# A change to a kernel

A Trainium2 kernel in raw Bass. Each change is traced through the code before it is run; then its result is given, and at the end why.

## The inputs

From the reference program:

~~~python
D_MODEL = 1024
BATCH = 1
SEQ = 256
DEPTH = 2
CHUNK = 64
Q_BLOCK = 128
NORM_EPS = 1e-6
RWKV_HEADS = 8
RWKV_HEAD_DIM = 64
RWKV_WIDTH = RWKV_HEADS * RWKV_HEAD_DIM
DECAY_LORA = 64
ICLR_LORA = 64
GATE_LORA = 128
DECAY_SCALE = math.exp(-0.5)
LNX_EPS = 64e-5
MLA_HEADS = 8
Q_LORA = 384
KV_LORA = 256
QK_NOPE = 64
QK_ROPE = 32
V_HEAD = 64
ROPE_THETA = 10000.0
D_FF = 2816
N_EXPERTS = 8
TOP_K = 2
D_FF_EXPERT = 3584
N_DENSE = (DEPTH + 1) // 2
N_MOE = DEPTH // 2
SHIFT_SIZES = (RWKV_WIDTH, RWKV_WIDTH, RWKV_WIDTH, DECAY_LORA, ICLR_LORA, GATE_LORA)
REST_SIZES = (Q_LORA, KV_LORA, QK_ROPE, D_MODEL, D_MODEL)
SHIFT_WIDTH = sum(SHIFT_SIZES)
IN_WIDTH = SHIFT_WIDTH + sum(REST_SIZES)
HEAD_DIM = 64
A_HEADS = 8
IDX_HEADS = 4
IDX_DIM = 64
TOPK_MAX = 256
B_HEADS = 4
B_VDIM = 2 * HEAD_DIM
D_A = A_HEADS * HEAD_DIM
D_B = B_HEADS * B_VDIM
FFN_HIDDEN = -(-8 * D_MODEL // (3 * 256)) * 256
EPS = 1e-6
DENSE_Q_BLOCK = 128
SPARSE_Q_BLOCK = 32
POS_OFFSET_MAX = 4096
def setup_inputs(seed=0):
    out = dict(first_inputs(seed))
    for name, value in second_inputs(seed + 1).items():
        if name != "x":
            out[name + "_2"] = value
    return out
def setup_inputs(seed=0):
    import zlib
    import numpy as np
    out = dict(_drawn_inputs(seed))
    spreads = {}
    factors = {'a0': 3.275,
     'k_k': 4.222,
     'lnx_g': 3.534,
     'lnx_b': 4.752,
     'q_norm': 7.506,
     'kv_norm': 3.501,
     'router_b': 3.096,
     'a_q_norm_2': 8.0,
     'a_k_norm_2': 8.0,
     'idx_k_norm_2': 3.684,
     'b_q_norm_2': 4.416,
     'b_k_norm_2': 4.991,
     'b_subln_2': 3.488}
    for name, (base, spread) in spreads.items():
        noise = np.random.default_rng([zlib.crc32(name.encode()), seed]).standard_normal(out[name].shape)
        drawn = base * np.exp(spread * noise) if base else spread * noise
        out[name] = __import__('jax').numpy.asarray(drawn.astype(out[name].dtype))
    for name, factor in factors.items():
        out[name] = (out[name] * factor).astype(out[name].dtype)
    return out
~~~

## The kernel

This version passes the check below. Parts that the changes do not touch are left out, as marked.

~~~python
import math
from contextlib import ExitStack
import numpy as np
import concourse.bass as bass
import concourse.mybir as mybir
F32 = mybir.dt.float32
I32 = mybir.dt.int32
ALU = mybir.AluOpType
ACT = mybir.ActivationFunctionType
AX = mybir.AxisListType
P = 128
T = 256
TT = T // P
D = 1024
KD = D // P
# ... lines 16 to 22 left out
SHIFT_M = 14
SHIFT_W = SHIFT_M * P
FF = 2816
FF_E = 3584
EXPERTS = 8
FW = 256
# ... lines 29 to 37 left out
STRIP = 32
# ... lines 39 to 47 left out
LATE = NS * STRIP - 3 * STRIP
FE = 512
CHUNKS_E = FF_E // FE
WIDE = 5
WAYS = 512
# ... lines 53 to 110 left out
    def put(name, a, rows=slice(0, P)):
        at, w = CONST[name]
# ... lines 113 to 154 left out
        self.n, self.pos, self.done, self.per = n, 0, [0] * n, 0
# ... lines 156 to 163 left out
        self.before, self.per = list(self.done), per
# ... lines 165 to 167 left out
        self.done = [b + trips * (d - b) for b, d in zip(self.before, self.done)]
def build(nc, A, out):
    ctx = ExitStack()
    with ctx:
        def sb(name, shape, dt=F32):
            return ctx.enter_context(nc.sbuf_tensor(name, shape, dt))
        def sem(name):
            return ctx.enter_context(nc.semaphore(name))
# ... lines 176 to 179 left out
        ones = sb("ones", [P, P])
# ... lines 181 to 183 left out
        sh = sb("sh", [P, SHIFT_M, T])
        qa = sb("qa", [P, 6, T])
        sg = sb("sg", [P, 16, T])
# ... lines 187 to 191 left out
        gain = sb("gain", [P, 8])
# ... lines 193 to 208 left out
        silu_ready = sem("silu_ready")
# ... lines 210 to 221 left out
        h_ready = sem("h_ready")
# ... lines 223 to 229 left out
        merged = sem("merged")
        mod_full, mod_summed, mod_copied = sem("mod_full"), sem("mod_summed"), sem("mod_copied")
        c_in, ident_in, cpad_zeroed = sem("c_in"), sem("ident_in"), sem("cpad_zeroed")
        out_stored = sem("out_stored")
        pos_in = sem("pos_in")
# ... lines 235 to 241 stand in the diff
        index_roped = sem("index_roped")
# ... lines 243 to 252 left out
        x_squared, squares_added = sem("x_squared"), sem("squares_added")
# ... lines 254 to 259 left out
        x_ready = sem("x_ready")
# ... lines 261 to 264 left out
        sent, heard, used_banks = {}, {}, {}
        def one(name):
            sent[name] = sent.get(name, 0) + 1
            return 1
        def counts_of(who):
# ... lines 270 to 272 left out
            def next_of(name, per=1):
                k = heard[who, name] = heard.get((who, name), 0) + per
                return k
            def read_out(key):
                b, k, per = used_banks[key]
                return drained[b], count(k + 1, per)
            def full(key):
                b, k, per = used_banks[key]
                return filled[b], count(k + 1, per)
            def stepped():
# ... lines 283 to 288 stand in the diff
            return drained[used_banks[key][0]]
# ... lines 290 to 296 left out
        def c(name, lo=0, hi=None):
            a, w = CONST[name]
            return con[:, a + lo:a + (w if hi is None else hi)]
        def over(ap, n):
            return ap.unsqueeze(1).to_broadcast([ap.shape[0], n, ap.shape[-1]])
        def each(ap, n):
            return ap.unsqueeze(2).to_broadcast([ap.shape[0], ap.shape[-1], n])
        ident, blk = c("ident"), c("blk")
# ... lines 305 to 308 left out
        def col2(l, name, j=0, n=1):
            i = l * V2_ROWS + V2[name] + j
            return pv[:, 2, i:i + n]
# ... lines 312 to 334 left out
        sq = h
# ... lines 336 to 346 left out
        FT = FF // P
        hidden = tiles(0, FT)
# ... lines 349 to 354 left out
        DOWN_PARTS = [(0, 4), (8, 4), (16, 3)]
        UP_UNITS, DOWN_UNITS = 2 * (FF // FW - 1), D // FW
        UNIT_PIECES = UP_UNITS + DOWN_UNITS * len(DOWN_PARTS)
# ... lines 358 to 399 left out
        qk, qkr = tiles(0, 20), tiles(5, 20)
# ... lines 401 to 407 left out
        pb2 = W4[:, 0:1536].rearrange("p (b n) -> p b n", b=4)
# ... lines 409 to 414 stand in the diff
        ahead, expert_of, taken, nth, keyed = (table(EXPERTS, EXPERTS) for _ in range(5))
# ... lines 416 to 435 left out
        def _(pe):
# ... lines 437 to 439 left out
            def mm(o, lhsT, rhs, start=True, stop=True, last=False, skip=False):
                ins = nc.tensor.matmul(o, lhsT, rhs, start=start, stop=stop, skip_group_check=skip)
                if wide_release and not last:
                    ins.then_inc(wide_used[wide_release.pop(0)], 1)
                elif release and not last:
                    ins.then_inc(ring_used[release.pop(0)], 1)
                return ins
            def take(key):
                b, k, per = used_banks[key] = banks.next()
                if k or per:
                    pe.wait_ge(drained[b], count(k, per))
                return bank[b], filled[b]
# ... lines 452 to 473 left out
            def piece(kc, n=None):
                s, k, per = slots.next()
                n = n or 2048 // kc
                pe.wait_ge(ring_loaded[s], count(k + 1, per) * 16)
                return s, (lambda k0, lo, hi: ring[:, s, k0 * n + lo:k0 * n + hi])
            def contract(o, kt, lhs, rhs):
                for k in range(kt):
                    ins = mm(o, lhs(k), rhs(k), k == 0, k == kt - 1, last=k == kt - 1)
                return ins
# ... lines 483 to 547 left out
            def keep_busy(n):
                key = ("warm", warm[0])
                warm[0] += 1
                t, f = take(key)
                for i in range(n):
                    ins = mm(t[:, 0:P], ident, con[:, 0:P], last=i in (0, n - 1))
                    if i == 0:
                        ins.then_inc(f, 1)
                ins.then_inc(reader_of(key), 1)
            def first_norm_sums(tag):
                place = []
                def pair(p):
                    if p == 0:
                        place.extend(take(tag + (0,)))
                    t, f = place
                    pe.wait_ge(x_squared, next_of("x_squared"))
                    for k in (2 * p, 2 * p + 1):
                        ins = mm(t[:, 0:T], ones[:, :], sq[:, k, :], k == 0, k == KD - 1, last=k == KD - 1)
                    if p == 3:
                        ins.then_inc(f, 1)
                return pair
            def zeroed_columns(key, take=take):
                t, f = take(key)
                mm(t[:, 0:TT], zeros, con[:, 0:TT], True, False, skip=True)
                return t, f
            def column_sums(t, k, src, by, final=False):
# ... lines 574 to 581 stand in the diff
                    ins = mm(t[:, a * P:(a + 1) * P], ncol[:, at + a:at + a + 1].to_broadcast([P, P]), ident, last=True)
                ins.then_inc(f, 1)
            def norm_sums(tag, take=take, single=False):
                def pair(p):
# ... lines 586 to 589 left out
                    if single:
                        pe.wait_ge(squares_added, next_of("squares_added"))
# ... lines 592 to 595 left out
                    else:
# ... lines 597 to 599 left out
                        pe.wait_ge(x_squared, next_of("x_squared", 3))
                        column_sums(t, 4, sq, one_)
                        column_sums(t, 5, sq, one_)
                        pe.wait_ge(x_squared, next_of("x_squared"))
                        column_sums(t, 6, sq, one_)
                        pe.wait_ge(x_squared, next_of("x_squared"))
                    column_sums(t, 7, sq, one_, True).then_inc(f, 1)
# ... lines 607 to 618 stand in the diff
                        column_sums(t1, k, sq, c("eps", 0, 1))
                        ins = column_sums(t1, k, sqg, ones[:, 0:1], k == 7)
                    ins.then_inc(f1, 1)
# ... lines 622 to 630 stand in the diff
            def project_tile(tag, kt, src, at, held):
# ... lines 632 to 636 left out
                contract(t[:, 0:T], kt, lambda k: w(k, m * P, m * P + P), lambda k: src[:, k, :]).then_inc(f, 1)
                if m == 16 // kt - 1:
                    release.append(s)
            def project(tag, kt, src, pair=None, parts=None, mods=0):
                def part(at, k):
                    if parts and at == 0:
                        pe.wait_ge(parts, next_of("merged"))
                    return src[:, k, :]
                n = 2048 // kt
                for q in range(D // n):
                    hand_mods(mods_ahead(q) if mods else 0)
                    s, w = piece(kt)
                    for m in range(n // P):
                        at = q * (n // P) + m
                        t, f = take(tag + (at,))
                        contract(t[:, 0:T], kt, lambda k: w(k, m * P, m * P + P), lambda k: part(at, k)).then_inc(f, 1)
                        if pair and at in (2, 4, 6):
                            pair(at // 2 - 1)
                    release.append(s)
                if pair:
                    pair(3)
            def ffn_up(key, first):
                s1, w1 = piece(8)
                s3, w3 = piece(8)
                for m in range(2):
                    t, f = take(key + (m,))
                    for half, w in ((0, w1), (1, w3)):
                        for k in range(KD):
                            moving = normed_h(k) if first and m == half == 0 else h[:, k, :]
                            ins = mm(t[:, half * T:half * T + T], w(k, m * P, m * P + P), moving,
                                     k == 0, k == KD - 1, last=(half == 1 and k == KD - 1))
                    ins.then_inc(f, 1)
                release.extend([s1, s3])
# ... lines 670 to 720 left out
            def hand_mods(n):
# ... lines 722 to 735 stand in the diff
                for n in range(UP_UNITS):
# ... lines 737 to 762 left out
            def combine(m, o):
                for j in range(NJ):
# ... lines 765 to 771 stand in the diff
                        ins = nc.tensor.transpose(t[:, i * P:(i + 1) * P], h[:, g * 4 + i, a * P:(a + 1) * P], ident)
# ... lines 773 to 857 left out
                for m in range(KD):
# ... lines 859 to 864 left out
                    else:
# ... lines 866 to 874 stand in the diff
            nc.tensor.transpose(t[:, 0:KD], c_rows, ident[0:KD, 0:KD]).then_inc(f, 1)
# ... lines 876 to 888 left out
            first = first_norm_sums(("n1", 0))
# ... lines 890 to 901 left out
            for l in range(2):
# ... lines 903 to 1160 left out
                else:
                    pe.wait_ge(router_in, next_of("router_in", 32))
                    t, f = take(("logit_parts",))
                    for k in range(KD):
# ... lines 1165 to 1172 stand in the diff
                    pe.wait_ge(squared, next_of("squared"))
                    sums(("hn", l, g), blk, n, sq2, take_beside)
# ... lines 1175 to 1181 left out
                def between(u):
                    if u == 5:
                        head_sums(0)
                    elif u == 9:
                        head_sums(1)
                    elif u == 11:
                        index_scores()
                    elif u == 13:
                        head_sums(2)
                    elif u == 18:
                        head_sums(3)
# ... lines 1193 to 1198 stand in the diff
                            held[:] = piece(8, 256)
                        s, w = held
                        t, f = take(("gt", l, m))
                        lo = m % 2 * P
                        contract(t[:, 0:T], KD, lambda k: w(k, lo, lo + P), lambda k: h[:, k, :]).then_inc(f, 1)
# ... lines 1204 to 1212 left out
                for _, n, kind in B2_PIECES:
# ... lines 1214 to 1216 left out
                    if kind == "nat":
                        for a in range(TT):
# ... lines 1219 to 1223 left out
                            between(u)
                            u += 1
                        nat += 1
# ... lines 1227 to 1234 stand in the diff
                        u += 1
                        for a in range(TT):
# ... lines 1237 to 1239 left out
                            if a:
# ... lines 1241 to 1251 stand in the diff
                            u += 1
# ... lines 1253 to 1259 left out
                attention(("A", l),
                          lambda u, a: qkr[side(u), u // 2, a * P:(a + 1) * P],
                          lambda u, n: qkr[side(u), 4 + u // 2, 0:n],
                          lambda hd, kt: avn[:, kt, hd * 64:hd * 64 + 64], side, take_beside, beside_a)
                pe.wait_ge(ysub, next_of("ysub"))
# ... lines 1265 to 1281 stand in the diff
            def fn(o, i, f, **kw):
                return nc.scalar.activation(o, i, f, **kw)
            def square_pair(p):
                fn(sq[:, 2 * p:2 * p + 2, :], x[:, 2 * p:2 * p + 2, :], ACT.Square).then_inc(x_squared, one("x_squared"))
# ... lines 1286 to 1376 left out
            def scale_mods(first, last):
                for n in range(first, last):
                    s, uses = mod_at_slot[n]
                    act.wait_ge(ring_loaded[s], uses * 16)
                    for k in range(KD):
# ... lines 1382 to 1391 stand in the diff
                for n in range(UP_UNITS + DOWN_UNITS):
# ... lines 1393 to 1398 stand in the diff
                        act.wait_ge(x_ready, next_of("x_ready"))
                        square_pair(n - UP_UNITS - 1)
                    act.wait_ge(*full(unit + ("a",)))
                    fn(to[:, 7, :], psum_of(unit + ("a",))[:, 0:P], ACT.Copy).then_inc(first_copied, one("first_copied"))
                    if mods:
                        ahead = n + 1 if n + 1 < UP_UNITS else UP_UNITS + len(DOWN_PARTS) * (n + 2 - UP_UNITS) - 1
                        scale_mods(scaled, mods_until(ahead + 2))
                        scaled = mods_until(ahead + 2)
# ... lines 1407 to 1636 left out
            for l in range(2):
                if l:
                    column_roots(("m1", l, 0), 0)
                def head_squares(i):
                    g, n = HN_GROUPS[i]
                    fn(sq2[:, 0:n, :], qk[:, g:g + n, :], ACT.Square).then_inc(squared, one("squared"))
                def head_roots(i):
                    g, n = HN_GROUPS[i]
                    if i:
                        act.wait_ge(headscaled, len(HN_GROUPS) * l + i)
# ... lines 1647 to 1653 stand in the diff
                    elif u == 8:
                        act.wait_ge(*read_out(("tr", l, 14)))
# ... lines 1656 to 1698 left out
                for _, n, kind in B2_PIECES:
# ... lines 1700 to 1709 left out
                    elif kind == "idx":
                        act.wait_ge(*full(("tr", l, 10)))
                        nc.scalar.activation(qk[:, 10, :], psum_of(("tr", l, 10))[:, 0:T], ACT.Copy
                                             ).then_inc(reader_of(("tr", l, 10)), 1)
                        between(u)
                        u += 1
                        for a in range(TT):
# ... lines 1717 to 1719 left out
                            between(u)
# ... lines 1721 to 1726 stand in the diff
                            between(u)
# ... lines 1728 to 1733 left out
                fn(sq2[:, :, :], oB2[:, :, :], ACT.Square).then_inc(squared, one("squared"))
# ... lines 1735 to 1752 stand in the diff
            gates = Turns(1)
            V = nc.vector
            def tt(o, a, b, op):
                return V.tensor_tensor(o, a, b, op)
            def ts(o, a, s1, s2=None, op0=ALU.mult, op1=ALU.add):
                return V.tensor_scalar(o, a, s1, s2, op0, op1) if s2 is not None else V.tensor_scalar(o, a, s1, None, op0)
# ... lines 1759 to 1769 left out
            def rows_of(key):
                rows = key[:-1] + ("rows",)
                dve.wait_ge(*full(rows))
                return psum_of(rows)[:, 0:T]
            def rows_read(key):
# ... lines 1775 to 1781 stand in the diff
                    inverse_columns(key)
# ... lines 1783 to 1790 stand in the diff
                    return
                dve.wait_ge(x_squared, next_of("x_squared", len(tiles) * (2 if p == 1 else 1)))
                for t in tiles:
                    ins = tt(t[:, 0:2, :], t[:, 0:2, :], t[:, 2 * p:2 * p + 2, :], ADD)
                if until == 1:
                    ins.then_inc(squares_added, one("squares_added"))
# ... lines 1797 to 1804 left out
                    next_of("x_squared", more * len(tiles))
# ... lines 1806 to 1829 left out
                def scaled(u):
                    b, st = u % 2, 12 + 2 * (u % 2)
                    dve.wait_ge(*full(tag + ("s", u)))
                    t = psum_of(tag + ("s", u))
                    stt(sm[:, b, :], t[:, 0:384], scale, mask, MUL, ADD).then_inc(reader_of(tag + ("s", u)), 1)
                    dve.wait_ge(*read_out(tag + ("s", u)))
                    V.tensor_reduce(small[:, st:st + 1], sm[:, b, 0:P], AX.X, ALU.max)
                    V.tensor_reduce(small[:, st + 1:st + 2], sm[:, b, P:3 * P], AX.X, ALU.max).then_inc(dve_step, 1)
                    dve.wait_ge(dve_step, stepped())
                    ts(small[:, st:st + 2], small[:, st:st + 2], -1.0).then_inc(scores_max, one("scores_max"))
# ... lines 1840 to 1903 left out
            def add_late(i):
# ... lines 1905 to 1910 left out
                for k in range(KD // 2):
                    scaled = w[:, (k + KD // 2) * T:(k + KD // 2 + 1) * T]
# ... lines 1913 to 1921 left out
            def add_half(n, width):
# ... lines 1923 to 1929 left out
                if width > 256:
                    ins.then_inc(dve_step, 1)
# ... lines 1932 to 1938 stand in the diff
                    half = KD // 2 if n < UP_UNITS else DOWN_PARTS[part][1]
# ... lines 1940 to 2004 left out
# ... lines 2005 to 2012 stand in the diff
                    more = n + 1 < UNIT_PIECES
                    part = mods_until(n + 2) - 1 if mods and mods_after(n + 2) else None
# ... lines 2015 to 2188 left out
            for l in range(2):
# ... lines 2190 to 2463 left out
                for ms in ((0, 1), (2, 3), (4, 5), (6,), (7,)) if l else ():
# ... lines 2465 to 2474 left out
                        dve.wait_ge(dve_step, stepped())
# ... lines 2476 to 2487 stand in the diff
                    by = rows_of(("m1", 0, 0))
# ... lines 2489 to 2495 stand in the diff
                    ins.then_inc(dve_step, 1)
                    rows_read(("nf", 0))
                    dve.wait_ge(dve_step, stepped())
                    dve.wait_ge(*read_out(("lam",)))
                    for b in range(2):
                        tt(small[:, 8 + b:9 + b], small[:, 5 + 2 * b:6 + 2 * b], small[:, 4 + 2 * b:5 + 2 * b], SUB).then_inc(dve_step, 1)
                        dve.wait_ge(dve_step, stepped())
                        ts(small[:, 8 + b:9 + b], small[:, 8 + b:9 + b], -LAM_INIT[b], op0=ADD).then_inc(dve_step, 1)
# ... lines 2504 to 2585 left out
                for m in range(KD):
# ... lines 2587 to 2590 left out
                    tt(tmp2[:, m % 4, :], t[:, 0:T], sg[:, m, :], MUL).then_inc(reader_of(("ua", l, m)), 1)
                    dve.wait_ge(*read_out(("ua", l, m)))
                    tt(mrg2[:, m, :], mrg2[:, m, :], tmp2[:, m % 4, :], ADD).then_inc(merged, one("merged"))
                for m in range(KD):
# ... lines 2595 to 2615 stand in the diff
            slots, wide_until = Turns(SLOTS), {}
            def load(src, kc, n):
                s, k, per = slots.next()
                if k or per:
                    sp_.wait_ge(ring_used[s], k + reg[0] * per if per else k)
                if s in wide_until:
                    sp_.wait_ge(wide_used[s // 2], wide_until.pop(s))
                sp_.dma_start(ring[:, s, 0:kc * n].rearrange("p (c n) -> p c n", c=kc), src).then_inc(ring_loaded[s], 16)
            def rows(w):
# ... lines 2625 to 2640 left out
            def fast_ffn(w1, w3, w2, mods=False):
                def begin_mods(piece_):
                    if mods and mods_after(piece_):
                        next_modulation(mods_after(piece_))
                for q in range(FF // FW):
                    for half, w in enumerate((w1, w3)):
                        load(rows(w)[:, :, q * FW:(q + 1) * FW], KD, FW)
                        begin_mods(2 * q + half)
                for g in range(DOWN_UNITS):
                    for j, (k0, half) in enumerate(DOWN_PARTS):
                        load(rows(w2)[:, k0:k0 + 2 * half, g * FW:(g + 1) * FW], 2 * half, FW)
                        begin_mods(2 + UP_UNITS + g * len(DOWN_PARTS) + j)
            for l in range(2):
# ... lines 2654 to 2677 left out
                else:
                    sp_.wait_ge(ids_ready, next_of("ids_ready"))
                    for n, (kind, i, k) in enumerate(PIECES):
# ... lines 2681 to 2690 left out
                        for r in range(EXPERTS):
                            if kind == "d":
                                row = i * FE + k // 2 * P
                                for to, col in ((n - 1) % WIDE, 0), (n % WIDE, WAYS):
                                    src = A["moe_w2"][0, bass.ds(expert[r], 1), row:row + P, col:col + WAYS]
                                    sp_.dma_start(wide[to][:, r * WAYS:(r + 1) * WAYS], src.rearrange("o p n -> p (o n)")
                                                  ).then_inc(wide_loaded[to], 16)
                            else:
                                to = n % WIDE
                                src = A["moe_w1" if kind == "g" else "moe_w3"][0, bass.ds(expert[r], 1), k * P:(k + 1) * P, i * FE:(i + 1) * FE]
# ... lines 2701 to 2704 left out
            for l in range(2):
# ... lines 2706 to 2708 left out
                matrix(A["w_up_a_2"][l], 4)
# ... lines 2710 to 2715 stand in the diff
                r = src.shape[0] if len(src.shape) == 2 else 1
# ... lines 2717 to 2777 left out
def kernel(**inputs):
# ... lines 2779 to 2784 left out
    for name in _INS + ["consts"]:
        a = constants() if name == "consts" else _np.ascontiguousarray(inputs[name])
        arrays[f"in_{name}_dram"] = a
        A[name] = nc.dram_tensor(f"in_{name}_dram", a.shape, _mybir.dt.from_np(a.dtype), kind="ExternalInput").ap()
# ... lines 2789 to 2792 left out
~~~

## The check

Each version is built for the chip and then run in the instruction-level simulator with its race detector on. The run must end, and the outputs must be finite and agree with the reference within bounds. A version can fail by a data race, a semaphore race, a deadlock, NaN or inf, wrong values, a read of memory that it has not written, or a refusal by the build. The simulator fills memory that was never written with NaN and refuses most reads of bytes that still belong to an earlier tile. The race detector takes semaphore waits and drains, with what follows from them, as order. Queue order serves between TensorE's matmuls and transposes, except in the row-tile case below; on another engine it does not order a compute instruction's write after an earlier compute instruction's read, whatever the distance. It also counts as data races, when nothing orders them, two engines on one PSUM bank and 32-partition quadrant, reads included; two matmuls from different row tiles of one tiling mode into one bank and quadrant; and two Pool instructions in which different Q7 cores both read or both write the same 16 partitions, the cores being counted from each operand's start partition. A wait on an engine's compute instruction covers its earlier compute instructions. Most reads of SBUF or PSUM bytes last written under another tensor's name are refused, padding included.

## Change 1, to the kernel above

~~~diff
--- before.py
+++ after.py
@@ -235,7 +235,8 @@
         powers_ready = sem("powers_ready")
         probs = sem("probs")
         qnormed = sem("qnormed")
-        scaled_h = sem("scaled_h")
+        scaled_h, scaled_x = sem("scaled_h"), sem("scaled_x")
+        last_copied = sem("last_copied")
         rooted = sem("rooted")
         inverted = sem("inverted")
         roped = sem("roped")
@@ -283,6 +284,8 @@
                 steps[0] += 1
                 return steps[0]
             return reg, count, next_of, read_out, full, stepped
+        def out_rows(first, a, n):
+            return h[:, 2 * a:2 * a + 2, :].rearrange("p j t -> p (j t)") if n == 4 else h[:, first + a, :]
         def psum_of(key):
             return area[used_banks[key][0]]
         def reader_of(key):
@@ -409,6 +412,7 @@
         oA2, oB2 = tiles(18, 4), tiles(19, 4)
         mrg2, tmp2 = tiles(12, 8), tiles(14, 4)
         xg, sqg = tiles(18, 8), sg[:, 0:8, :]
+        x_scaled, row_scale = sg[:, 8:16, :], sh[:, 12, :]
         picked, placed, unpicked = words(16), words(16), words(16)
         keys, ranks, ids, key_of, left, most, more, need = (words(8) for _ in range(8))
         upto, before, base, nth_at, nth_rank = (words(8) for _ in range(5))
@@ -574,8 +578,9 @@
                 for a in range(TT):
                     ins = mm(t[:, a:a + 1], src[:, k, a * P:(a + 1) * P], by, False, final, last=final, skip=True)
                 return ins
-            def norm_rows(key, at, take=take):
-                keep_busy(2)
+            def norm_rows(key, at, take=take, busy=2):
+                if busy:
+                    keep_busy(busy)
                 pe.wait_ge(inverted, next_of("inverted"))
                 t, f = take(key + ("rows",))
                 for a in range(TT):
@@ -607,12 +612,19 @@
                     norm_rows(tag, 2, take)
                     keep_busy(4 if tag[0] in ("n1", "n2") else 2)
                 return pair
+            def late_norm(key, take, sums):
+                def first():
+                    t, f = zeroed_columns(key + (0,), take)
+                    pe.wait_ge(squares_added, next_of("squares_added"))
+                    for k, squares in sums:
+                        if squares:
+                            pe.wait_ge(x_squared, next_of("x_squared", squares))
+                        ins = column_sums(t, k, sq, ones[:, 0:1], k == 7)
+                    ins.then_inc(f, 1)
+                return first, lambda: norm_rows(key, 2, take, 0)
             def two_norm_sums():
-                def pair(p):
-                    if p < 3:
-                        return
-                    (t0, f0), (t1, f1) = zeroed_columns(("nf", 0)), zeroed_columns(("m1", 0, 0))
-                    keep_busy(8)
+                def first():
+                    (t0, f0), (t1, f1) = [zeroed_columns(key, take_beside) for key in (("nf", 0), ("m1", 0, 0))]
                     pe.wait_ge(squares_added, next_of("squares_added"))
                     for k, squares in ((0, 6), (6, 2), (7, 2)):
                         pe.wait_ge(x_squared, next_of("x_squared", squares))
@@ -622,9 +634,7 @@
                     for k in (0, 6, 7):
                         ins = column_sums(t0, k, sq, ones[:, 0:1], k == 7)
                     ins.then_inc(f0, 1)
-                    norm_rows(("m1", 0), 2)
-                    norm_rows(("nf",), 6)
-                return pair
+                return first, lambda: norm_rows(("m1", 0), 2, take_beside, 0)
             def normed_h(k):
                 pe.wait_ge(h_ready, next_of("h_ready"))
                 return h[:, k, :]
@@ -722,14 +732,58 @@
                 for _ in range(n):
                     s, k, _ = slots.next()
                     mod_at_slot[len(mod_at_slot)] = s, k + 1
-            def fast_ffn(key, rows, pair, mods=False):
+            def first_hidden(key, norm):
+                s1, w1 = piece(8)
+                s3, w3 = piece(8)
+                for m in range(2):
+                    t, f = take(key + (m,))
+                    for half, w in ((0, w1), (1, w3)):
+                        for k in range(KD):
+                            if m == half == 0:
+                                pe.wait_ge(scaled_x, next_of("scaled_x"))
+                            ins = mm(t[:, half * T:half * T + T], w(k, m * P, m * P + P), x_scaled[:, k, :],
+                                     k == 0, k == KD - 1, last=(half == 1 and k == KD - 1))
+                        if m == 0:
+                            if half == 1:
+                                ins.then_inc(f, 1)
+                            norm[half]()
+                    if m:
+                        ins.then_inc(f, 1)
+                release.extend([s1, s3])
+                pe.wait_ge(h_ready, next_of("h_ready", KD))
+            def outs(first, n):
+                pe.wait_ge(x_ready, next_of("x_ready", 2 if n > 2 else 1 if first == 4 else 2))
+                if n == 4:
+                    for a in range(TT):
+                        t, f = take(("out", first, a))
+                        for i in range(4):
+                            ins = nc.tensor.transpose(t[:, i * P:(i + 1) * P], x[:, first + i, a * P:(a + 1) * P], ident)
+                        ins.then_inc(f, 1)
+                else:
+                    for a in range(TT):
+                        if first == 6 or a == 0:
+                            t, f = take(("out", first, a))
+                        at = a * T if first < 6 else 0
+                        for i in range(2):
+                            ins = nc.tensor.transpose(t[:, at + i * P:at + (i + 1) * P],
+                                                      x[:, first + i, a * P:(a + 1) * P], ident)
+                        if first == 6 or a:
+                            ins.then_inc(f, 1)
+            def fast_ffn(key, rows, pair, mods=False, norm=None, final=False):
                 def pass_mods(piece_):
                     hand_mods(mods_after(piece_) if mods else 0)
                 def behind(n):
                     pass_mods(n + 2)
                     if mods and n == UNIT_PIECES - 2:
                         folded_columns()
-                ffn_up(key + (0,), True)
+                    if final and n == UNIT_PIECES - 1 - len(DOWN_PARTS):
+                        outs(0, 4)
+                    elif final and n == UNIT_PIECES - 2:
+                        outs(4, 2)
+                if norm:
+                    first_hidden(key + (0,), norm)
+                else:
+                    ffn_up(key + (0,), True)
                 pass_mods(1)
                 pe.wait_ge(*read_out(rows))
                 summed = next_of("token_sums_ready", 1 + len(DOWN_PARTS)) - len(DOWN_PARTS)
@@ -765,7 +819,7 @@
                     ins = mm(o, y_of(j)[:, m * P:(m + 1) * P], pick_out[:, j, :], j == 0, j == NJ - 1,
                              last=j == NJ - 1, skip=True)
                 return ins
-            def experts(norm):
+            def experts():
                 def turned_tokens(a, g):
                     t, f = take(("hnat", a, g))
                     for i in range(4):
@@ -866,9 +920,6 @@
                         ins = combine(m, accum[:, m, :])
                         if m % 2 or m == KD - 2:
                             ins.then_inc(acc_full, one("acc_full"))
-                    if m in (3, 5, 7):
-                        norm(m // 2 - 1)
-                norm(3)
             pe.wait_ge(ident_in, next_of("ident_in", 16))
             pe.wait_ge(c_in, next_of("c_in", 16))
             t, f = take(("c",))
@@ -1165,8 +1216,9 @@
                         r = slice(STRIP * (k % 4), STRIP * (k % 4 + 1))
                         ins = mm(t[r, 0:T], rt[:, k * STRIP:(k + 1) * STRIP], normed_h(k), k < 4, k >= 4, last=True, skip=True)
                     ins.then_inc(f, 1)
-                    experts(two_norm_sums())
-                pe.wait_ge(x_ready, next_of("x_ready", 5))
+                    experts()
+                if l == 0:
+                    pe.wait_ge(x_ready, next_of("x_ready", 5))
             for l in range(2):
                 def head_sums(i):
                     g, n = HN_GROUPS[i]
@@ -1193,6 +1245,7 @@
                     elif u == 22:
                         head_sums(4)
                 nat, u, held = 0, 0, []
+                norm = late_norm(("m1", 1), take, [(0, 0), (1, 0), (4, 3), (5, 0), (6, 1), (7, 1)]) if l else two_norm_sums()
                 def gate_tiles(tag, hd):
                     for m in GATES_AT[tag][hd + 1]:
                         if m % 2 == 0:
@@ -1227,8 +1280,9 @@
                     elif kind == "idx":
                         t, f = take(("tr", l, 10))
                         for k in range(KD):
+                            hk = normed_h(k)
                             for half in range(2):
-                                ins = mm(t[64 * half:64 * half + 64, 0:T], w(k, 0, 64), h[:, k, :], k == 0, k == KD - 1,
+                                ins = mm(t[64 * half:64 * half + 64, 0:T], w(k, 0, 64), hk, k == 0, k == KD - 1,
                                          last=k == KD - 1, skip=True)
                         ins.then_inc(f, 1)
                         between(u)
@@ -1241,11 +1295,30 @@
                                 release.append(s)
                             between(u)
                             u += 1
+                    elif u == 0:
+                        for m in range(2):
+                            t, f = take(("tr", l, kind + m))
+                            for k in range(KD):
+                                if m == 0:
+                                    pe.wait_ge(scaled_x, next_of("scaled_x"))
+                                elif k == KD // 2:
+                                    norm[1]()
+                                ins = mm(t[:, 0:T], w(k, m * P, m * P + P), x_scaled[:, k, :], k == 0, k == KD - 1,
+                                         last=k == KD - 1)
+                            ins.then_inc(f, 1)
+                            if m == 0:
+                                norm[0]()
+                            else:
+                                release.append(s)
+                            between(u)
+                            u += 1
+                        if l == 0:
+                            norm_rows(("nf",), 6, take_beside, 0)
+                        pe.wait_ge(x_ready, next_of("x_ready", 5))
                     else:
                         for m in range(2):
                             t, f = take(("tr", l, kind + m))
-                            contract(t[:, 0:T], KD, lambda k: w(k, m * P, m * P + P),
-                                     lambda k: h[:, k, :] if u else normed_h(k)).then_inc(f, 1)
+                            contract(t[:, 0:T], KD, lambda k: w(k, m * P, m * P + P), lambda k: h[:, k, :]).then_inc(f, 1)
                             if m:
                                 release.append(s)
                             between(u)
@@ -1265,17 +1338,10 @@
                 project(("ub", l), 4, oB2)
                 pe.wait_ge(*read_out(("A", l, "o", 7)))
                 project(("ua", l), 4, oA2)
-                project(("wo2", l), 8, mrg2, norm_sums(("m2", l), take_beside, True), merged)
-                fast_ffn(("ffn2", l), ("m2", l, "rows"), norm_sums(("m1", 1)) if l == 0 else None)
-                if l == 0:
-                    pe.wait_ge(x_ready, next_of("x_ready", 5))
-            for g in range(2):
-                pe.wait_ge(x_ready, next_of("x_ready", 2))
-                for a in range(TT):
-                    t, f = take(("out", a, g))
-                    for i in range(4):
-                        ins = nc.tensor.transpose(t[:, i * P:(i + 1) * P], x[:, g * 4 + i, a * P:(a + 1) * P], ident)
-                    ins.then_inc(f, 1)
+                project(("wo2", l), 8, mrg2, None, merged)
+                fast_ffn(("ffn2", l), ("m2", l, "rows"), None, False,
+                         late_norm(("m2", l), take_beside, [(0, 0), (6, 4), (7, 1)]), l == 1)
+            outs(6, 2)
         @block.scalar
         def _(act):
             reg, count, next_of, read_out, full, stepped = counts_of("act")
@@ -1382,10 +1448,31 @@
                         w = ring[:, s, k * T:(k + 1) * T]
                         ins = fn(w, w, ACT.Copy, scale=cpad[:, k, 11:12])
                     ins.then_inc(part_scaled, 1)
-            def fast_ffn(key, squares, mods=False):
+            def store(first, a, n):
+                act.dma_start(out[0, a * P:(a + 1) * P, first * P:(first + n) * P], out_rows(first, a, n)).then_inc(out_stored, 16)
+            def outs(first, n):
+                if n == 4:
+                    for a in range(TT):
+                        act.wait_ge(*full(("out", first, a)))
+                        fn(out_rows(first, a, n), psum_of(("out", first, a))[:, 0:n * P], ACT.Copy
+                           ).then_inc(reader_of(("out", first, a)), 1)
+                        act.wait_ge(*read_out(("out", first, a)))
+                        store(first, a, n)
+                else:
+                    act.wait_ge(*full(("out", first, 0)))
+                    fn(h[:, first:first + 2, :].rearrange("p j t -> p (j t)"), psum_of(("out", first, 0)), ACT.Copy
+                       ).then_inc(reader_of(("out", first, 0)), 1)
+                    act.wait_ge(*read_out(("out", first, 0)))
+                    for a in range(TT):
+                        store(first, a, n)
+            def fast_ffn(key, squares, mods=False, norm=False, final=False):
                 for m in range(2):
-                    act.wait_ge(*full(key + (0, m)))
-                    fn(sh[:, m, :], psum_of(key + (0, m))[:, 0:T], ACT.Silu).then_inc(silu_ready, 1)
+                    if norm:
+                        act.wait_ge(*read_out(key + (0, m)))
+                        fn(sh[:, m, :], sh[:, 4 + 2 * m, :], ACT.Silu).then_inc(silu_ready, 1)
+                    else:
+                        act.wait_ge(*full(key + (0, m)))
+                        fn(sh[:, m, :], psum_of(key + (0, m))[:, 0:T], ACT.Silu).then_inc(silu_ready, 1)
                 scaled = mods_until(2)
                 if mods:
                     scale_mods(MODS_EARLY, scaled)
@@ -1393,6 +1480,9 @@
                     unit, to = key + ("unit", n), parts[n % 3]
                     if mods and n == UP_UNITS + DOWN_UNITS - 1:
                         copy_folded()
+                    if final and n == UP_UNITS + DOWN_UNITS - 1:
+                        outs(0, 4)
+                        outs(4, 2)
                     if squares and n > UP_UNITS:
                         if n == UP_UNITS + 1:
                             table_of_roots()
@@ -1647,7 +1737,8 @@
                     root_by_log([(("hn", l, g, j), min(2, n - 2 * j)) for j in range((n + 1) // 2)], rs2, 64, 0)
                 def between(u):
                     if u == 2:
-                        act.wait_ge(*read_out(("tr", l, 10)))
+                        for m in (8, 9, 10):
+                            act.wait_ge(*read_out(("tr", l, m)))
                         head_squares(0)
                     elif u == 5:
                         head_roots(0)
@@ -1721,6 +1812,10 @@
                             u += 1
                     else:
                         for m in range(2):
+                            if kind == 8:
+                                between(u)
+                                u += 1
+                                continue
                             act.wait_ge(*full(("tr", l, kind + m)))
                             nc.scalar.activation(qk[:, kind + m, :], psum_of(("tr", l, kind + m))[:, 0:T], ACT.Copy
                                                  ).then_inc(reader_of(("tr", l, kind + m)), 1)
@@ -1735,18 +1830,13 @@
                 attention(("A", l), beside_a)
                 projected_squares("wo2", l)
                 column_roots(("m2", l, 0), 0)
-                fast_ffn(("ffn2", l), l == 0)
-            next_of("x_ready", 4)
-            for g in range(2):
-                for a in range(TT):
-                    act.wait_ge(*full(("out", a, g)))
-                    nc.scalar.activation(h[:, 2 * (2 * a + g):2 * (2 * a + g) + 2, :].rearrange("p j t -> p (j t)"), psum_of(("out", a, g))[:, 0:512], ACT.Copy
-                                         ).then_inc(reader_of(("out", a, g)), 1)
-                    act.wait_ge(*read_out(("out", a, g)))
-                    act.dma_start(out[0, a * P:(a + 1) * P, g * 512:(g + 1) * 512],
-                                  h[:, 2 * (2 * a + g):2 * (2 * a + g) + 2, :].rearrange("p j t -> p (j t)")
-                                  ).then_inc(out_stored, 16)
-            act.wait_ge(out_stored, 64)
+                fast_ffn(("ffn2", l), l == 0, False, True, l == 1)
+            next_of("x_ready", 5)
+            act.wait_ge(*full(("out", 6, 0)))
+            fn(out_rows(6, 0, 2), psum_of(("out", 6, 0))[:, 0:T], ACT.Copy).then_inc(last_copied, 1)
+            act.wait_ge(last_copied, 1)
+            store(6, 0, 2)
+            act.wait_ge(out_stored, 96)
         @block.vector
         def _(dve):
             reg, count, next_of, read_out, full, stepped = counts_of("dve")
@@ -1775,7 +1865,7 @@
                 rows = key[:-1] + ("rows",)
                 at = 8 if key[0] != "nf" else 10
                 V.tensor_copy(ncol[:, at:at + 1], psum_of(rows)[:, 0:1]).then_inc(reader_of(rows), 1)
-            def full_norm(key, dst, gains, done, name, first=False):
+            def full_norm(key, dst, gains, done, name, first=False, keep=False):
                 if first:
                     by = rs[:, 0, :]
                 else:
@@ -1783,8 +1873,16 @@
                     by = rows_of(key)
                 for j in range(KD):
                     stt(dst[:, j, :], x[:, j, :], gains[:, j:j + 1], by, MUL, MUL).then_inc(done, one(name))
-                if not first:
+                if keep:
+                    keep_rows(key)
+                elif not first:
                     rows_read(key)
+            def keep_rows(key):
+                rows = key[:-1] + ("rows",)
+                V.tensor_copy(row_scale, psum_of(rows)[:, 0:T]).then_inc(reader_of(rows), 1)
+                dve.wait_ge(*read_out(rows))
+            def scaled(m, src, gain):
+                ts(x_scaled[:, m, :], src, gain).then_inc(scaled_x, one("scaled_x"))
             def add_squares(p, both=False, more=1, until=2):
                 tiles = [sq, sqg] if both else [sq]
                 if p == 0 or p > until:
@@ -1932,7 +2030,7 @@
                     halved[0] = stepped()
                 else:
                     ins.then_inc(ring_used[s], 1)
-            def fast_ffn(key, add_to_x, mods=False):
+            def fast_ffn(key, add_to_x, mods=False, norm=False):
                 loaded = {}
                 def weights(n):
                     _, part, _ = unit_of_piece(n)
@@ -2005,8 +2103,16 @@
                 for m in range(2):
                     dve.wait_ge(*full(key + (0, m)))
                     _, k, _ = gates.next()
-                    dve.wait_ge(silu_ready, k + 1)
-                    tt(hidden[:, m, :], psum_of(key + (0, m))[:, T:2 * T], sh[:, m, :], MUL).then_inc(reader_of(key + (0, m)), 1)
+                    t = psum_of(key + (0, m))
+                    if norm:
+                        tt(sh[:, 4 + 2 * m:6 + 2 * m, :], t.rearrange("p (i t) -> p i t", t=T), over(row_scale, 2), MUL
+                           ).then_inc(reader_of(key + (0, m)), 1)
+                        dve.wait_ge(*read_out(key + (0, m)))
+                        dve.wait_ge(silu_ready, k + 1)
+                        tt(hidden[:, m, :], sh[:, 5 + 2 * m, :], sh[:, m, :], MUL)
+                    else:
+                        dve.wait_ge(silu_ready, k + 1)
+                        tt(hidden[:, m, :], t[:, T:2 * T], sh[:, m, :], MUL).then_inc(reader_of(key + (0, m)), 1)
                 before = None
                 for n in range(UNIT_PIECES):
                     u, _, final = unit_of_piece(n)
@@ -2476,12 +2582,20 @@
                     for m in ms:
                         ins = ts(xg[:, m, :], x[:, m, :], col1(0, "norm_final", m))
                     ins.then_inc(x_ready, one("x_ready"))
+                    dve.wait_ge(x_ready, sent["x_ready"])
+                    for m in ms:
+                        scaled(m, xg[:, m, :], col2(0, "attn_norm", m))
                     if ms[-1] in (5, 6):
                         add_squares(ms[-1] - 4, True, 2)
                 dve.wait_ge(x_ready, sent["x_ready"])
             for l in range(2):
+                def first_tiles():
+                    for m in (8, 9):
+                        dve.wait_ge(*full(("tr", l, m)))
+                        tt(qk[:, m, :], psum_of(("tr", l, m))[:, 0:T], row_scale, MUL).then_inc(reader_of(("tr", l, m)), 1)
                 if l:
-                    full_norm(("m1", l, 0), h, col2(l, "attn_norm", 0, 8), h_ready, "h_ready")
+                    full_norm(("m1", l, 0), h, col2(l, "attn_norm", 0, 8), h_ready, "h_ready", keep=True)
+                    first_tiles()
                 else:
                     inverse_columns(("m1", 0, 0))
                     inverse_columns(("nf", 0), 4)
@@ -2489,7 +2603,8 @@
                     for j in range(KD):
                         stt(h[:, j, :], xg[:, j, :], col2(0, "attn_norm", j), by, MUL, MUL
                             ).then_inc(h_ready, one("h_ready"))
-                    rows_read(("m1", 0, 0))
+                    keep_rows(("m1", 0, 0))
+                    first_tiles()
                     by = rows_of(("nf", 0))
                     for j in range(KD):
                         ins = tt(x[:, j, :], xg[:, j, :], by, MUL)
@@ -2595,21 +2710,29 @@
                     dve.wait_ge(*full(("wo2", l, m)))
                     t = psum_of(("wo2", l, m))
                     tt(x[:, m, :], t[:, 0:T], x[:, m, :], ADD).then_inc(reader_of(("wo2", l, m)), 1)
+                    dve.wait_ge(*read_out(("wo2", l, m)))
+                    scaled(m, x[:, m, :], col2(l, "ffn_norm", m))
                     if m in (4, 6):
                         add_squares(m // 2 - 1, more=2)
                 dve.wait_ge(*read_out(("wo2", l, 7)))
-                full_norm(("m2", l, 0), h, col2(l, "ffn_norm", 0, 8), h_ready, "h_ready")
+                full_norm(("m2", l, 0), h, col2(l, "ffn_norm", 0, 8), h_ready, "h_ready", keep=True)
                 dve.wait_ge(h_ready, sent["h_ready"])
                 def add_to_x(g, quarters):
-                    for lo, n in ((0, 1), (1, 1)) if (l, g) == (0, 3) else ((0, 2),):
+                    for lo, n in ((0, 1), (1, 1)) if g == 3 else ((0, 2),):
                         m = 2 * g + lo
                         new = quarters[:, 2 * lo:2 * lo + 2 * n, :].rearrange("p i t -> p (i t)")
                         old = x[:, m:m + n, :].rearrange("p j t -> p (j t)")
                         tt(old, old, new, ADD).then_inc(x_ready, one("x_ready"))
+                    if l == 0:
+                        dve.wait_ge(x_ready, sent["x_ready"])
+                        for m in (2 * g, 2 * g + 1):
+                            scaled(m, x[:, m, :], col2(1, "attn_norm", m))
                     if (l, g) == (0, 2):
                         add_squares(1, until=1)
-                fast_ffn(("ffn2", l), add_to_x)
+                fast_ffn(("ffn2", l), add_to_x, False, True)
                 dve.wait_ge(x_ready, sent["x_ready"])
+            dve.wait_ge(*full(("out", 6, 1)))
+            V.tensor_copy(out_rows(6, 1, 2), psum_of(("out", 6, 1))[:, 0:T]).then_inc(last_copied, 1)
         @block.sync
         def _(sp_):
             reg, count, next_of, read_out, full, stepped = counts_of("sp")
@@ -2710,6 +2833,8 @@
                 matrix(A["w_out_2"][l], 8)
                 w = A["w_ffn_in_2"][l]
                 fast_ffn(w[:, 0:FF], w[:, FF:2 * FF], A["w_ffn_out_2"][l])
+            sp_.wait_ge(last_copied, 2)
+            sp_.dma_start(out[0, P:T, 6 * P:8 * P], out_rows(6, 1, 2)).then_inc(out_stored, 16)
         @block.gpsimd
         def _(pool):
             def vector_in(v, row, src, n=P, col=0):
~~~

### Trace

1. The hunks in order.
- Semaphores `scaled_x` and `last_copied` are added, with `out_rows` giving views of h for output staging.
- `x_scaled` is sg[:, 8:16] and `row_scale` is sh[:, 12].
- PE: `norm_rows` gains `busy`. `late_norm` and a new `two_norm_sums` place the norm sums inside the first projection.
- PE: `first_hidden` multiplies gain-scaled x before the row norm is known. `outs` transposes x in groups (0,4), (4,2), (6,2). `experts` loses its norm argument. The `idx` piece waits h_ready per k, and u == 0 gets its own branch.
- ACT: new `store` and `outs`, Silu from sh[:, 4] and sh[:, 6], no copies for kind 8, and a new tail that waits out_stored at 96.
- DVE: `keep_rows`, `scaled`, `first_tiles`, the normed gate path, a split g == 3 addition, and a tail copy into h[:, 7].
- SP: one store after `last_copied` reaches 2.

2. Does `scaled_x` balance? PE waits once per k in each first tile, so 8 per norm. DVE increments 8 in each of four norms: m = 0..7 over `ms`, then after wo2 l=0, in `add_to_x` at l=0 (g=0..3, two each), then after wo2 l=1. PE reads in that order. Each producer is DVE alone, so count k identifies tile k. Balanced.

3. Are the x tiles ready before being scaled? After wo2, `dve.wait_ge(*read_out(("wo2", l, m)))` follows the addition that writes x[:, m]. In `add_to_x`, `dve.wait_ge(x_ready, sent["x_ready"])` stands in front of `scaled`. The same wait covers xg in the MoE tail. Each read is closed by its own wait.

4. Could `x_scaled` overwrite gates in sg[8:16] still being read? The last gate reads are the DVE products of `ub` and `ua`. The first `scaled` after them waits for a DVE wo2 addition, whose completion covers earlier DVE instructions. The gate tiles of the new layer are written only after PE has issued later products than those reading `x_scaled`. Users of sg during the MoE are left out.

5. x_squared in `late_norm`: m2 asks for 4 then 1, total 5; m1 at l=1 asks for 3, 1, 1, total 5, and the latter matches the old `next_of("x_squared", 3)`, then 1, then 1. `two_norm_sums` keeps its 6, 2, 2. No drift appears.

6. Can the first projection deadlock? At l=0, u=0, m=0: 8 scaled tiles, `norm[0]()` makes the sums, and DVE then inverts. At m=1, k=4, PE waits `inverted` and issues the m1 rows. DVE forms h, does `keep_rows`, and waits tr 8 and tr 9, which PE finishes without DVE. PE then issues the nf rows, for which DVE waits next. No cycle is visible; the size of the beside bank set is left out.

7. Do `qk[:, 8]` and `qk[:, 9]`, now written by DVE, reach ACT in order? `for m in (8, 9, 10): act.wait_ge(*read_out(("tr", l, m)))` precedes head_squares(0), and the `reader_of` increments are on the DVE products. Ordered.

8. In the normed gate path, DVE reads one PSUM tensor of [P, 2, T] and SBUF `row_scale`, and writes sh[:, 4:6] or sh[:, 6:8]. That is one PSUM input, so it is legal. ACT waits `read_out` before Silu, and DVE waits silu_ready k+1 before the hidden product. That product has no increment of its own now. PE reads the hidden tiles only in the down units, and a later DVE increment covers earlier DVE instructions; the exact waits there are left out.

9. x_ready at l=1: DVE gives g=0,1,2 one each and g=3 two, total 5. PE takes 2, 1, 2. `outs(0, 4)` needs g=0 and g=1; `outs(4, 2)` needs g=2; `outs(6, 2)` needs all. Staging: h[:, 0:2], h[:, 2:4], h[:, 4:6], h[:, 6], h[:, 7] are disjoint. PE's reads of h in the up units come before the transposes that ACT waits on.

10. out_stored: ACT issues 2 stores for (0,4), 2 for (4,2) and 1 for (6, a=0), which is 80. SP adds 16, giving 96. The final wait is for the full total.

11. The tail of `last_copied`. ACT: `fn(out_rows(6, 0, 2), ...).then_inc(last_copied, 1)`, then `act.wait_ge(last_copied, 1)`, then `store(6, 0, 2)`. DVE: `V.tensor_copy(out_rows(6, 1, 2), ...).then_inc(last_copied, 1)`. Both raise the same semaphore from 0. Does anything make ACT's increment the first? DVE waits only for `full(("out", 6, 1))`, a PE event. PE's `take` for ("out", 6, 1) waits for an older user of its bank, not for ACT's copy of ("out", 6, 0), as the two are consecutive turns. So DVE's increment is unordered with ACT's.

12. What follows: value 1 may come from DVE while ACT's copy into h[:, 6] is unfinished, and the ACT-queue DMA would then read h[:, 6] early. The Trainium skill, on PSUM and engine queues, states that the sequencer waits only for dispatch of prior instructions, not completion, so queue order does not close this. In the likely timing ACT goes first, since its transposes come two instructions earlier, so the values would be right. The wait at 1 is still one that either of two different increments can meet. SP's `wait_ge(last_copied, 2)` needs both and is sound.

13. Ranking: steps 2 to 10 close or rest on unseen lines without a visible fault. Step 11 is a structural fault on every schedule: a wait for 1 with two unordered incrementers. The same defect could be named as a data race on h[:, 6], but the actual order probably satisfies the wait with ACT's own increment, leaving the ambiguous semaphore as what a detector names. The forecast is a semaphore race at `act.wait_ge(last_copied, 1)`.

Verdict before the run: it fails with a semaphore race (chance of passing: 10 in 100).

### Result

The version failed with a semaphore race.

~~~text
SemaphoreRace: Activation (I-16391) waits for semaphore $177 last_copied >= 1, which can be met by Activation (I-16389) (incremented it to 1) and also by DVE (I-21865) (incremented it to 2): on hardware the wait may pass after either.
~~~

## Trying a fix

Step 11 found it: Activation I-16389 is the h[:, 6] copy, I-16391 its wait for `last_copied` >= 1, and DVE I-21865 the h[:, 7] copy. ACT needs its bank's read count, as in `outs`; SP's store needs only DVE's increment.

~~~diff
--- before.py
+++ after.py
@@ -1834,6 +1834,6 @@
             next_of("x_ready", 5)
             act.wait_ge(*full(("out", 6, 0)))
-            fn(out_rows(6, 0, 2), psum_of(("out", 6, 0))[:, 0:T], ACT.Copy).then_inc(last_copied, 1)
-            act.wait_ge(last_copied, 1)
+            fn(out_rows(6, 0, 2), psum_of(("out", 6, 0))[:, 0:T], ACT.Copy).then_inc(reader_of(("out", 6, 0)), 1)
+            act.wait_ge(*read_out(("out", 6, 0)))
             store(6, 0, 2)
             act.wait_ge(out_stored, 96)
@@ -2834,5 +2834,5 @@
                 w = A["w_ffn_in_2"][l]
                 fast_ffn(w[:, 0:FF], w[:, FF:2 * FF], A["w_ffn_out_2"][l])
-            sp_.wait_ge(last_copied, 2)
+            sp_.wait_ge(last_copied, 1)
             sp_.dma_start(out[0, P:T, 6 * P:8 * P], out_rows(6, 1, 2)).then_inc(out_stored, 16)
         @block.gpsimd
~~~

ACT now waits on its own bank's reader count, whose earlier increments PE's `take` orders before this use, and `last_copied` has DVE as its only producer. The SP store touches only h[:, 7], so 1 suffices; `out_stored` stays at 96. The main risk is another fault of the large change, such as the `hidden` product that lost its increment or a reuse of sg, that the first report hid. Chance of passing: 82 in 100.

The patched version passed the check.

The run confirms that the two hunks together pass; neither was run alone, and the patched version was not run on a chip. The patch cures the fault: ACT waits on its own bank's count, and SP's 1 can come only from DVE's copy. It gives up no overlap and no part of the change; SP even drops a wait for ACT's copy. The faults that the forecast feared under the first report did not show.

## Why change 1 failed

The rule is the message's: a wait that either of two unordered increments can meet "may pass after either". Before the change, ACT made all the output copies and waited for each with `read_out` on that bank's own count, which no copy on another engine could meet.

A chip could be harmed (not run). If DVE finished first, ACT's DMA could read h[:, 6] before its copy had landed. The Trainium skill, in its page on PSUM, says the sequencer waits only for prior instructions to be dispatched, so ACT's queue order gives no protection.

The trace in hindsight. The trace's forecast was right, and steps 11 and 12, which decided it, hold. Recounted: 5 ACT stores give 80 and SP's 16 make 96; x_ready gives 2 + 1 + 2 = 5; `scaled_x` rises by 8 in each of four norms.

The values 1 and 2 in the message bear out step 12's guess that ACT went first in the simulated run. The early read of h[:, 6] in step 12 is the same fault, and the patched version does not have it. Steps 4, 6 and 8 rested partly on left-out lines; the patched version keeps the code they examined and passes. Step 11's bank turns were likewise inferred from lines partly left out.

To carry over. When a semaphore takes increments from two engines, check every wait for less than the full total. An increment that the wait does not count is safe if it is ordered after the wait or after the increments that the wait counts. If it is ordered after neither and the increments are equal, as here, it can meet the wait, which then does not prove that the counted work has finished.
